# A change to a kernel

A Trainium2 kernel in raw Bass. Each change is traced through the code before it is run; then its result is given, and at the end why.

## The inputs

From the reference program:

~~~python
D_MODEL = 1024
BATCH = 1
SEQ = 1024
DEPTH = 1
N_META = 16
D_CONV = D_MODEL
CONV_WIDTH = 31
HG_HEADS = 8
HG_DK = 128
HG_DV = D_MODEL // HG_HEADS
D_HK = HG_HEADS * HG_DK
D_HV = HG_HEADS * HG_DV
CHUNK = 64
EPS = 1e-6
SPLIT_SIZES = (D_CONV, D_CONV, D_CONV, D_HK, D_HK, D_HV, D_HV, D_MODEL, D_MODEL)
D_IN = D_CONV * 3 + D_HK * 2 + D_HV * 2 + D_MODEL * 2
_first_inputs = first_inputs
_narrow_inputs = first_inputs
LEFT_CHUNKS = 8
BAND = (LEFT_CHUNKS + 1) * CHUNK
ATT_HEAD_DIM = 64
ATT_HEADS = D_MODEL // 128
ATT_WIDTH = ATT_HEADS * ATT_HEAD_DIM
REL_CLIP = 128
CONV_CH = D_MODEL // 4
CONV_K = 3
SG_WIDTH = D_MODEL // 4
SG_GROUPS = 4
SG_GROUP_DIM = SG_WIDTH // SG_GROUPS
SG_BLOCK = 128
GROUP_DIM = 64
MIX_WIDTH = ATT_WIDTH + CONV_CH + SG_WIDTH
N_GROUPS = MIX_WIDTH // GROUP_DIM
IN_WIDTH = 3 * ATT_WIDTH + 3 * CONV_CH + 2 * SG_WIDTH
D_FF = 4 * D_MODEL
_first_inputs_2 = second_inputs
_narrow_inputs_2 = second_inputs
D_MIX = D_MODEL
OFF_Q = 0
def setup_inputs(seed=0):
    out = dict(first_inputs(seed))
    for name, value in second_inputs(seed + 1).items():
        if name != "x":
            out[name + "_2"] = value
    for name, value in third_inputs(seed + 2).items():
        if name != "x":
            out[name + "_3"] = value
    return out
def setup_inputs(seed=0):
    import zlib
    import numpy as np
    out = dict(_drawn_inputs(seed))
    spreads = {}
    factors = {'rel_bias_2': 2.765}
    for name, (base, spread) in spreads.items():
        noise = np.random.default_rng([zlib.crc32(name.encode()), seed]).standard_normal(out[name].shape)
        drawn = base * np.exp(spread * noise) if base else spread * noise
        out[name] = __import__('jax').numpy.asarray(drawn.astype(out[name].dtype))
    for name, factor in factors.items():
        out[name] = (out[name] * factor).astype(out[name].dtype)
    return out
~~~

## The kernel

This version passes the check below. Parts that the changes do not touch are left out, as marked.

~~~python
from contextlib import ExitStack
import numpy as np
import concourse.bass as bass
from concourse import mybir
F = mybir.dt.float32
FR = mybir.dt.float32r
I32 = mybir.dt.int32
ACT = mybir.ActivationFunctionType
ALU = mybir.AluOpType
AX = mybir.AxisListType.X
ADD, SUB, MUL, MAX, MIN = ALU.add, ALU.subtract, ALU.mult, ALU.max, ALU.min
COPY, SQUARE, EXP, SQRT = ACT.Copy, ACT.Square, ACT.Exp, ACT.Sqrt
# ... lines 13 to 15 left out
KT = 8
META = 16
TM = T + META
TAPS = 31
HIST = TAPS - 1
EPS = 1e-6
# ... lines 22 to 26 left out
BAND = 640
# ... lines 28 to 43 left out
    CONSTS[_name] = (_n, _w)
    _n += _w
NCONST = _n
# ... lines 47 to 60 stand in the diff
DOWN_FIRST = ((0, 0), (0, 1), (0, 2), (1, 0), (1, 1), (1, 2), (0, 3), (1, 3))
class Signal:
    def __init__(self, sem, at, draft):
        self.sem, self.at, self.draft, self.n = sem, at, draft, 0
    def tick(self, *key, by=1):
        self.n += by
        assert not self.draft or key not in self.at, key
        self.at[key] = self.n
        return self.sem, by
# ... lines 70 to 80 left out
class Signals:
    def __init__(self, new):
# ... lines 83 to 86 left out
        self.hi, self.lo = new("weight_hi"), new("weight_lo")
        self.gemm, self.h_used = new("product_done"), new("tile_used")
        self.h_hi, self.h_lo_v, self.h_lo_p = new("tile_hi"), new("tile_lo_dve"), new("tile_lo_pool")
        self.ev, self.ev_v = new("evacuated_act"), new("evacuated_dve")
# ... lines 91 to 96 stand in the diff
        self.cv_pe, self.cv_act, self.cv_dve = new("conv_products"), new("conv_act"), new("conv_dve")
        self.sp_pe, self.sp_act, self.sp_dve = new("spatial_products"), new("spatial_act"), new("spatial_dve")
        self.gn_pe, self.gn_act, self.gn_dve = new("group_sums"), new("group_act"), new("group_dve")
        self.at_pe, self.at_act, self.at_dve = new("attention_products"), new("attention_act"), new("attention_dve")
        self.sc_dve = new("short_conv_dve")
        self.ml_act, self.ml_dve = new("mlp_hi"), new("mlp_dve")
# ... lines 103 to 113 left out
    def of(self, *key):
        return self.at[key]
# ... lines 116 to 127 left out
    def add(self, job):
        self.jobs.append(job)
        return job
# ... lines 131 to 136 left out
def pause(n):
    for _ in range(n):
        yield
# ... lines 140 to 145 left out
def flat(ap):
    return ap.rearrange("p a b -> p (a b)")
# ... lines 148 to 152 left out
def fp(ap):
    return ap.bitcast(F)
def program(nc, A, tables, draft):
    ctx = ExitStack()
    def new(name):
        return Signal(ctx.enter_context(nc.semaphore(name)), tables.setdefault(name, {}), draft)
# ... lines 159 to 161 left out
    raw = sb("raw", [P, 2, KT * 128])
    wh = sb("wh", [P, 2, KT * 128], FR)
    wl = sb("wl", [P, 2, KT * 128], FR)
    hh = sb("hh", [P, KT, TM], FR)
    hl = sb("hl", [P, KT, TM], FR)
    vec = sb("vec", [P, NVEC])
    cst = sb("cst", [P, NCONST])
    rr = sb("rr", [P, 2, 9])
    gmix = sb("gmix", [P, 8])
    O = X = MX = Y = B0 = sb("B0", [P, KT, T])
    psum = ctx.enter_context(nc.psum_tensor("psum", [P, 8, 512], F))
# ... lines 173 to 202 left out
    with ExitStack() as s:
# ... lines 204 to 207 left out
        bias = sb("bias", [P, 2, BAND], F, s)
# ... lines 209 to 227 left out
    with ExitStack() as s:
# ... lines 229 to 233 left out
        row = sb("row", [4, 2, T], F, s)
# ... lines 235 to 246 left out
    with ExitStack() as s:
        xc = sb("xc", [P, 8, T], F, s)
    with ExitStack() as s:
        hdh3 = sb("hdh3", [P, 4, T], FR, s)
        hdl3 = sb("hdl3", [P, 4, T], FR, s)
        t7 = sb("t7", [P, 6, T], F, s)
        R7 = sb("R7", [P, T], F, s)
        acc7 = sb("acc7", [P, T], F, s)
# ... lines 255 to 258 left out
    def V(name, i=0, n=1):
        return vec[:, VECS[name][0] + i:VECS[name][0] + i + n]
# ... lines 261 to 263 left out
    ident, ones = C("ident"), C("ones")
# ... lines 265 to 268 left out
    pairs = Banks([psum[:, 0:2, :], psum[:, 2:4, :]])
    head = Banks([psum[:, 4, :]])
    aux = Banks([psum[:, 5, :], psum[:, 6, :], psum[:, 7, :]])
    S, TL, PT, OUT = psum[:, 4:6, :], psum[:, 5, 0:128], psum[:, 6, :], psum[:, 7, :]
# ... lines 273 to 280 left out
        return c.gemm(i, 1 if i in DOWN else 0)
# ... lines 282 to 285 left out
    def side_of(ap, hf):
        return ap[:, hf * 512:(hf + 1) * 512]
    def on_pool(ver, k):
        return k in GP_TILES and (ver, k) != ("mix", 5)
# ... lines 290 to 299 left out
                sg[:, 1, 0:T], av[:, 0, 0:T])[m]
    def up_buf(tmp6, u):
        return tmp6[:, 3 + u % 3, :]
# ... lines 303 to 310 stand in the diff
        return n, 128 * (i % 8 + 1) - n
    taps = flat(psum[:, 6:8, :])
    KEEP_X = (6, 7, 4, 5, 0, 1, 2, 3)
# ... lines 314 to 318 left out
    def tensor():
        pe = nc.tensor
        side = Side()
        def grab(ring, key, until):
            x, old = ring.take(key, until)
# ... lines 324 to 331 stand in the diff
                lead = [(hd[:, 0:HEAD], 0, HEAD)]
                groups = [parts, lead] if first else [parts + lead]
            else:
                groups = [[(pr[:, j, :], off + j * 512, 512) for j in halves]]
            for g in groups:
                for n, (w, x) in enumerate(((a, xh), (b, xh), (a, xl))):
                    for out, c0, width in g:
                        ins = pe.matmul(out, w, x[:, k, c0:c0 + width], start=first and n == 0, stop=final and n == 2)
            return ins
# ... lines 341 to 347 stand in the diff
                ins = three(pr, hd, i, k, k, k == 0, k == KT - 1, hh, hl, META)
                if last and k < KT - 1:
                    ins.then_inc(*c.h_used.tick(i, k))
                if k < KT - 1:
                    side.turn()
            ins.then_inc(*c.gemm.tick(i, 0))
# ... lines 354 to 360 stand in the diff
                ins = three(pr, None, i, k, k, k == 0, k == KT - 1, hh, hl, META, (hf,))
                if k < KT - 1:
                    side.turn()
            ins.then_inc(*c.gemm.tick(i, 0))
            side.turn()
        def duo(i, ver, untils, lead=None, order=tuple(range(KT))):
            prs, hds = [None, None], [None, None]
            for e, n in duo_steps():
                k = order[n]
                if n == 0:
# ... lines 371 to 377 stand in the diff
                if n == KT - 1:
                    ins.then_inc(*c.gemm.tick(i + e, 0))
                side.turn()
        def token_sums(st, acc, off=0, meta=False):
            x = grab(aux, ("tok", st), c.root(st))
            for n in range(8):
                ins = pe.matmul(x[:, n:n + 1], acc[:, off + n * 128:off + (n + 1) * 128], ones[:, 0:1],
                                start=True, stop=True)
            if meta:
                ins = pe.matmul(x[0:META, 8:9], acc[:, 0:META], ones[:, 0:1], start=True, stop=True)
            ins.then_inc(*c.tok.tick(st))
        def spread(st, slot, meta=False):
# ... lines 390 to 410 left out
        def half_spread(st, hf, slot, x):
            for n in range(4):
                a = 4 * hf + n
                ins = pe.matmul(x[:, n * 128:(n + 1) * 128], rr[:, slot, a:a + 1].to_broadcast([P, P]), ident,
                                start=True, stop=True)
            ins.then_inc(*c.bc.tick(st, hf, slot))
# ... lines 417 to 619 left out
        def attention(j):
# ... lines 621 to 629 left out
            for n in range(19):
                m = n - 3
                if n < 16:
                    hd, i = n // 8, n % 8
                    nk, k0 = keys(n)
                    lo = 64 * hd
# ... lines 636 to 661 left out
                if 0 <= n - 2 < 16:
                    m2 = n - 2
# ... lines 664 to 718 left out
        pe.wait_ge(*c.acc_v("n5", 7))
# ... lines 720 to 722 left out
        def mlp(base, xh, xl):
            for g in range(8):
                for k in range(4):
# ... lines 726 to 741 stand in the diff
                                pe.wait_ge(*c.ml_dve("lo", base, k, 1))
                            else:
                                pe.wait_ge(*c.ml_dve("lo", base, 4 * g + k))
                        ins = three(prs[e], None, i, k, 4 * e + k, k == 0, k == 3, xh, xl, 0)
# ... lines 746 to 879 left out
        for hf in range(2):
# ... lines 881 to 883 left out
            side.add(rest("v1", hf))
        for hf in range(2):
            for u in range(4):
# ... lines 887 to 917 stand in the diff
            side.drain()
# ... lines 919 to 925 stand in the diff
        half_spread("v2", 1, 1, x[:, 1, :])
    def scalar():
        se = nc.scalar
        side = Side()
        done = [0]
        def split(n):
            while done[0] <= min(n, NSLAB - 1):
                i = done[0]
                done[0] += 1
                s = i % 2
                se.wait_ge(*c.weight_in[s](i))
                if i >= 2:
                    se.wait_ge(*spent(i - 2))
                se.activation(wh[:, s, :], raw[:, s, :], COPY).then_inc(*c.hi.tick(i))
# ... lines 940 to 955 left out
        def high(ver, k, src, ready, c0=META, n=T):
# ... lines 957 to 960 left out
        def roots(st, slot, func, meta=False, **kw):
            se.wait_ge(*c.tok(st))
            x, r = aux.of("tok", st), rr[:, slot, :]
            if meta:
                se.activation(r[0:META, 8:9], x[0:META, 8:9], func, **kw)
            se.activation(r[:, 0:8], x[:, 0:8], func, **kw).then_inc(*c.root.tick(st))
        def rows(st, R, meta=False):
# ... lines 968 to 980 left out
        for k in range(KT):
            se.wait_ge(*c.loaded("x", k))
            dst = acc0[:, :] if k == 0 else sq0[:, (k - 1) % 2, :]
# ... lines 984 to 1234 left out
        se.activation(ra, ra, SQRT, bias=EPS).then_inc(*c.root.tick("o1", "sqrt"))
        se.wait_ge(*c.inv("o2", "mean"))
        se.activation(rb, rb, SQRT, bias=EPS).then_inc(*c.root.tick("o2", "sqrt"))
# ... lines 1238 to 1268 left out
        def attention(j):
# ... lines 1270 to 1274 left out
            for n in range(19):
                m = n - 3
                yield
                if 0 <= n - 2 < 16:
                    m2 = n - 2
# ... lines 1280 to 1365 left out
        for m in range(8):
# ... lines 1367 to 1373 left out
            dst = acc5[:, :] if m == 0 else t5[:, (m - 1) % 3, :]
# ... lines 1375 to 1379 left out
        def mlp(base, ver, tmp6, xh, after=None):
            for g in range(8):
                for k in range(4):
# ... lines 1383 to 1391 left out
                    elif TWICE[base] and u < 7:
                        se.wait_ge(*c.ml_dve("lo", base, 3, 1))
                    elif u >= 3:
                        se.wait_ge(*c.ml_dve("lo", base, u - 3))
                    q = up_buf(tmp6, u)
                    se.activation(q, flat(pairs.of(i, 0)), ACT.Relu).then_inc(*c.ev.tick("up", base, u))
                    se.wait_ge(*c.ml_dve("sq", base, u))
# ... lines 1399 to 1407 stand in the diff
                        after(2 * j + 1)
            if not TWICE[base]:
                split(down_at(base, 7, 3) + 2)
        def square_n6(m):
            se.wait_ge(*c.ev_v("dn", MLP2, 7, m))
            if m >= 4:
                se.wait_ge(*c.acc_v("n6", m - 3))
            dst = acc5[:, :] if m == 0 else t5[:, (6 + m) % 3, :]
# ... lines 1416 to 1482 left out
        def pooled(g):
            for j in range(2):
                se.wait_ge(*c.pl_pe(g, j))
                se.activation(Y[:, 4 + g, j * 512:(j + 1) * 512], aux.of("py", g, j), COPY,
                              scale=V("pscale", g)).then_inc(*c.ev.tick("py", g, j))
# ... lines 1488 to 1505 left out
        high("cat", 3, Y[:, 3, :], c.ms_dve("y", 3, 1))
        pooled(POOLS[3])
# ... lines 1508 to 1517 stand in the diff
            se.activation(r, r, SQRT, bias=LN_EPS).then_inc(*c.root.tick(st, hf))
# ... lines 1519 to 1555 stand in the diff
            if 4 * hf + u > 5:
                se.wait_ge(*c.ml_dve("lo", MLP3, u - 2, 0))
            se.activation(up_half(t7, u, hf), pairs.of(MLP3 + 4 * hf + u, 0)[:, hf, :],
                          ACT.Relu).then_inc(*c.ev.tick("up", MLP3, u, hf))
        def up_high(u, hf):
            se.wait_ge(*c.ml_dve("sq", MLP3, u, hf))
            se.activation(side_of(hdh3[:, u, :], hf), up_half(t7, u, hf), COPY).then_inc(*c.ml_act.tick("hi", MLP3, u, hf))
        todo = ((), (0, 1), (2, 3, 4), (5, 6, 7))
# ... lines 1564 to 1569 left out
        for u in range(4):
            split(MLP3 + 4 + u + 1)
            up_high(u, 0)
            relu_half(u, 1)
            if u:
# ... lines 1575 to 1609 stand in the diff
        def low(ver, k, src, c0=META, n=T):
            if on_pool(ver, k):
                return
            ve.wait_ge(*c.h_hi(ver, k))
            ve.tensor_tensor(hl[:, k, c0:c0 + n], src, fp(hh[:, k, c0:c0 + n]), SUB).then_inc(*c.h_lo_v.tick(ver, k))
        def inverse(st, slot, meta=False):
# ... lines 1616 to 1645 left out
        ve.tensor_tensor(lbv[:, 0, :], lbv[:, 1, :], lbv[:, 2, :], ADD).then_inc(*c.small.tick("sum"))
# ... lines 1647 to 1684 left out
        def hgrn(h):
# ... lines 1686 to 1689 left out
            def keep(lv):
                m = masks[:, lv:lv + 1, :].to_broadcast([P, 4, 128])
                for g in range(2):
                    dst, src = chunks(Ab[:, g * 512:(g + 1) * 512], 4), chunks(aux.of("A", h, lv, g), 4)
# ... lines 1694 to 1790 left out
            def add(k):
                ve.wait_ge(*c.sq("cs", k))
                if k > 1:
                    ve.wait_ge(*c.acc_v("cs", k - 1))
                ve.tensor_tensor(accc[:, :], accc[:, :], tmp[:, (23 + k) % 3, :], ADD).then_inc(*c.acc_v.tick("cs", k))
# ... lines 1796 to 1887 left out
        for n, st in enumerate(("o1", "o2")):
# ... lines 1889 to 2004 left out
                    ve.tensor_tensor(osq, oh, oh, MUL).then_inc(*c.at_dve.tick("sq", j, hd))
# ... lines 2006 to 2028 left out
        for m in range(2):
# ... lines 2030 to 2038 left out
            for n in (1, 2):
                ve.wait_ge(*c.sc_dve("tap", m, n - 1))
                key = ("tap", m, 1) if n == 1 else ("c", m)
# ... lines 2042 to 2078 left out
            ve.tensor_tensor(q, q, q, MUL).then_inc(*c.ml_dve.tick("sq", base, u, *hf))
            ve.wait_ge(*c.ml_act("hi", base, u, *hf))
            ve.tensor_tensor(xl, q, fp(xh), SUB).then_inc(*c.ml_dve.tick("lo", base, u, *hf))
        def mlp(base, tmp6, xh, xl, after=None):
            if TWICE[base]:
                for u, hf in ((0, 0), (1, 0), (0, 1), (2, 0), (1, 1), (3, 0), (2, 1), (3, 1)):
                    up(base, u, up_half(tmp6, u, hf), side_of(xh[:, u, :], hf), side_of(xl[:, u, :], hf), hf)
            for g in range(8):
                for k in range(4):
                    u = 4 * g + k
# ... lines 2089 to 2106 stand in the diff
                ve.wait_ge(*c.sq("n6", m - 1))
                if m > 2:
                    ve.wait_ge(*c.acc_v("n6", m - 2))
                ve.tensor_tensor(acc5[:, :], acc5[:, :], t5[:, (5 + m) % 3, :], ADD).then_inc(*c.acc_v.tick("n6", m - 1))
# ... lines 2111 to 2157 left out
        def mlstm(h):
# ... lines 2159 to 2204 left out
            for n in range(8):
                x, dn, hn = aux.of("h", h, n), den[:, 1, n:n + 1], h3[:, n * 128:(n + 1) * 128]
                ve.wait_ge(*c.ms_pe("h", h, n))
                ve.tensor_scalar(dn, x[:, 128:129], -1.0, None, MUL).then_inc(*c.ms_dve.tick("minus", h, n))
# ... lines 2209 to 2240 left out
        for h in range(4):
            s = h % 2
            for n, (m, dst) in enumerate(((h, q3[:, s, :]), (4 + h, k3[:, s, :]))):
# ... lines 2244 to 2250 left out
                for t in range(1, 4):
                    ve.wait_ge(*c.ms_dve("tap", h, n, t - 1))
                    key = ("tap", h, n, t) if t < 3 else ("cv", h, n)
# ... lines 2254 to 2281 left out
                ve.tensor_tensor(q[:, w:], src[:, w:], src[:, 0:T - w], ADD).then_inc(*c.pl_dve.tick("sum", g, t))
# ... lines 2283 to 2300 left out
        def add_up(st, m, hf, first):
            if m == first + 1:
                ve.tensor_tensor(side_of(sums, hf), side_of(X[:, first, :], hf), side_of(X[:, m, :], hf),
                                 ADD).then_inc(*c.acc_v.tick(st, "sum", m, hf))
            elif m > first:
                ve.wait_ge(*c.acc_v(st, "sum", m - 1, hf))
                key = (st, "sum", hf) if m == 7 else (st, "sum", m, hf)
                ve.tensor_tensor(side_of(sums, hf), side_of(sums, hf), side_of(X[:, m, :], hf),
# ... lines 2309 to 2320 stand in the diff
            ve.wait_ge(*c.tok(st, hf))
            ve.tensor_scalar(d, x[:, 0:4], 1.0 / 1024, None, MUL).then_inc(*c.inv.tick(st, hf, "mean"))
            ve.wait_ge(*c.inv(st, hf, "mean"))
            ve.tensor_tensor(r, d, d, MUL).then_inc(*c.inv.tick(st, hf, "square"))
            ve.wait_ge(*c.inv(st, hf, "square"))
            ve.scalar_tensor_tensor(r, x[:, 4:8], 1.0 / 1024, r, MUL, SUB).then_inc(*c.inv.tick(st, hf, "var"))
            ve.wait_ge(*c.root(st, hf))
            ve.reciprocal(r, r).then_inc(*c.inv.tick(st, hf))
        def half_norm(st, k, hf, g):
            x = side_of(X[:, k, :], hf)
            rows = [aux.of("row", st, hf, z) if (st, hf) != ("v2", 1) else pairs.of("row", st, hf)[:, z, :]
                    for z in range(2)]
            ve.wait_ge(*c.bc(st, hf, 0))
            ve.tensor_tensor(x, x, rows[0], SUB).then_inc(*c.nrm.tick(st, "mean", k, hf))
            ve.wait_ge(*c.nrm(st, "mean", k, hf))
            ve.wait_ge(*c.bc(st, hf, 1))
            ve.scalar_tensor_tensor(x, x, V(g, k), rows[1], MUL, MUL).then_inc(*c.nrm.tick(st, k, hf))
        def half_low(ver, k, hf):
            if on_pool(ver, k):
# ... lines 2340 to 2352 stand in the diff
        def less_mean(m):
            ve.wait_ge(*c.loaded("xc", m))
            ve.scalar_tensor_tensor(xc[:, m, :], xc[:, m, :], ALPHA, R7[:, :], MUL, SUB).then_inc(*c.nrm.tick("m1", m))
        def half_evac(m, hf):
            ve.wait_ge(*c.gemm(OUT3 + 4 * hf + m, 0))
            ve.tensor_tensor(side_of(X[:, m, :], hf), side_of(xc[:, m, :], hf), pairs.of(OUT3 + 4 * hf + m, 0)[:, hf, :],
                             ADD).then_inc(*c.ev_v.tick("x3", m, hf))
            ve.wait_ge(*c.ev_v("x3", m, hf))
            if m == 4:
                ve.wait_ge(*c.acc_v("v1", "sum", 3))
                ve.tensor_tensor(side_of(sums, hf), side_of(sums, hf), side_of(X[:, 4, :], hf),
                                 ADD).then_inc(*c.acc_v.tick("v1", "sum", 4, hf))
            else:
                add_up("v1", m, hf, 2)
        first_evac(0)
# ... lines 2368 to 2396 stand in the diff
            half_evac(m, 1)
            if m > 4:
                add_square("v1", m - 1, 1)
            for k in todo[m]:
# ... lines 2401 to 2405 left out
        half_stats("v1", 1)
        for k in range(KT):
            half_norm("v1", k, 1, "ln1_g")
            if k:
# ... lines 2410 to 2457 stand in the diff
        done = [0]
        def split(n):
            while done[0] <= min(n, NSLAB - 1):
                i = done[0]
# ... lines 2462 to 2468 stand in the diff
        def duo(i):
            split(i + 1)
# ... lines 2471 to 2474 left out
        def low(ver, k, src, c0=META, n=T):
# ... lines 2476 to 2608 left out
        def half_low(ver, k, hf):
            a = META + 512 * hf
            gp.wait_ge(*c.h_hi(ver, k, hf))
            gp.tensor_tensor(hl[:, k, a:a + 512], side_of(X[:, k, :], hf), fp(hh[:, k, a:a + 512]),
                             SUB).then_inc(*c.h_lo_p.tick(ver, k, hf))
        duo(OUT3)
# ... lines 2615 to 2633 stand in the diff
        done = [0]
        def fetch(n):
            while done[0] <= min(n, NSLAB - 1):
# ... lines 2637 to 2643 stand in the diff
            if before:
                sp.wait_ge(*before)
            sp.dma_start(out, in_).then_inc(*s.tick(*key, by=16))
        def store(key, out, in_):
# ... lines 2648 to 2779 left out
        for hf in range(2):
# ... lines 2781 to 2892 left out
    bias = I["rel_bias_2"][0][:, rel]
# ... lines 2894 to 2911 left out
def kernel(**inputs):
# ... lines 2913 to 2917 left out
    for draft in (True, False):
        nc = bacc.Bacc("TRN2", target_bir_lowering=False, num_devices=1)
        A = {n: nc.dram_tensor("in_" + n, arrays["in_" + n].shape, F, kind="ExternalInput").ap() for n in _INS}
        A["out"] = nc.dram_tensor("out_y", [KT, P, T], F, kind="ExternalOutput").ap()
# ... lines 2922 to 2925 left out
~~~

## The check

Each version is built for the chip and then run in the instruction-level simulator with its race detector on. The run must end, and the outputs must be finite and agree with the reference within bounds. A version can fail by a data race, a semaphore race, a deadlock, NaN or inf, wrong values, a read of memory that it has not written, or a refusal by the build. The simulator fills memory that was never written with NaN and refuses most reads of bytes that still belong to an earlier tile. The race detector takes semaphore waits and drains, with what follows from them, as order. Queue order serves between TensorE's matmuls and transposes, except in the row-tile case below; on another engine it does not order a compute instruction's write after an earlier compute instruction's read, whatever the distance. It also counts as data races, when nothing orders them, two engines on one PSUM bank and 32-partition quadrant, reads included; two matmuls from different row tiles of one tiling mode into one bank and quadrant; and two Pool instructions in which different Q7 cores both read or both write the same 16 partitions, the cores being counted from each operand's start partition. A wait on an engine's compute instruction covers its earlier compute instructions. Most reads of SBUF or PSUM bytes last written under another tensor's name are refused, padding included.

## Change 1, to the kernel above

~~~diff
--- before.py
+++ after.py
@@ -47,14 +47,14 @@
 HGRN, GATE, CONV, GATE_C, REC, CNV, OUT1 = 0, 24, 32, 64, 72, 80, 88
 SGU, QKV, SHORT, OUT2, MLP2 = 96, 100, 112, 118, 126
 GATES3, HEADS3, POOL3, OUT3, MLP3 = 190, 191, 207, 211, 223
-NSLAB = 295
-WEIGHTS = (list(range(219)) + list(range(215, 223)) + list(range(219, 283)) + list(range(279, 283)))
+NSLAB = 294
+WEIGHTS = (list(range(219)) + list(range(215, 223)) + list(range(219, 283)) + list(range(280, 283)))
 TWICE = {MLP2: 0, MLP3: 4}
 def up_at(base, u):
     return base + (TWICE[base] if u > 3 else 0) + 8 * (u // 4) + u % 4
 def down_at(base, g, j):
     return base + TWICE[base] + 8 * g + 4 + j
-DOWN = {down_at(m, g, j) for m in (MLP2, MLP3) for g in range(8) for j in range(4)} | set(range(NSLAB - 4, NSLAB))
+DOWN = {down_at(m, g, j) for m in (MLP2, MLP3) for g in range(8) for j in range(4)} | set(range(NSLAB - 3, NSLAB))
 BEFORE = {"rec": 71, "cnv": 79, "mrg": 87, "nx2": 95, "mix": 117, "ff2": 125, "nx3": 185, "cat": 210}
 GP_TILES = (3, 5, 7)
 DOWN_REST = tuple((e, k) for e in range(2) for k in range(4))
@@ -91,6 +91,7 @@
         self.sq, self.acc_v, self.acc_p = new("squares"), new("sums_dve"), new("sums_pool")
         self.tok, self.root, self.inv = new("token_sums"), new("token_roots"), new("token_inverses")
         self.bc, self.row, self.nrm = new("rows_spread"), new("rows_kept"), new("normed")
+        self.nrm_p = new("normed_pool")
         self.small = new("small_vectors")
         self.hg_pe, self.hg_act = new("hgrn_products"), new("hgrn_act")
         self.hg_dve, self.hg_pool = new("hgrn_dve"), new("hgrn_differences")
@@ -303,8 +304,8 @@
     def up_half(tmp6, u, hf):
         n = 4 * hf + u
         return side_of(tmp6[:, 3 + n % 6 // 2, :], n % 2)
-    def sq_half(m, hf):
-        return side_of(t7[:, m % 2, :], hf)
+    def square_of(m):
+        return t7[:, (0, 0, 1, 3, 4, 5, 0, 1)[m], :] if m else acc7[:, :]
     sums = t7[:, 2, :]
     def keys(i):
         n = min(BAND, 128 * (i % 8 + 1))
@@ -324,8 +325,12 @@
             if old:
                 pe.wait_ge(*old)
             return x
+        split_in = set()
         def three(pr, hd, i, k, kw, first, final, xh, xl, off, halves=(0, 1)):
             s = i % 2
+            if (i, kw // 4) not in split_in:
+                split_in.add((i, kw // 4))
+                pe.wait_ge(*c.lo(i, kw // 4))
             a, b = wh[:, s, kw * 128:(kw + 1) * 128], wl[:, s, kw * 128:(kw + 1) * 128]
             if hd is not None:
                 parts = [(pr[:, j, 0:REST], HEAD + j * REST, REST) for j in range(2)]
@@ -341,7 +346,6 @@
         def gemm(i, until, lead=None, ready=None, last=False):
             pr = grab(pairs, (i, 0), until)
             hd = grab(head, (i,), lead) if lead else None
-            pe.wait_ge(*c.lo(i))
             for k in range(KT):
                 if ready:
                     pe.wait_ge(*low_done(ready, k))
@@ -354,7 +358,6 @@
             side.turn()
         def gemm_half(i, hf, until, ver=None):
             pr = grab(pairs, (i, 0), until)
-            pe.wait_ge(*c.lo(i))
             for k in range(KT):
                 if ver:
                     pe.wait_ge(*low_done(ver, k, hf))
@@ -371,7 +374,6 @@
                     prs[e] = grab(pairs, (i + e, 0), untils[e])
                     if e == 0 and lead:
                         hds[0] = grab(head, (i,), lead)
-                    pe.wait_ge(*c.lo(i + e))
                 if e == 0:
                     pe.wait_ge(*low_done(ver, k))
                 ins = three(prs[e], hds[e], i + e, k, k, n == 0, n == KT - 1, hh, hl, META)
@@ -726,16 +728,12 @@
                     u = 4 * g + k
                     if u > 3 or (u > 1 and not TWICE[base]):
                         gemm(up_at(base, u), c.ev("up", base, u), last=(u == 31 and base == MLP2))
-                if g == 7 and TWICE[base]:
-                    continue
-                for j in range(4):
+                for j in range(1 if g == 7 and TWICE[base] else 4):
                     i = down_at(base, g, j)
                     prs = [None, None]
                     for e, k in DOWN_FIRST if j == 0 else DOWN_REST:
                         if k == 0:
                             prs[e] = grab(pairs, (i, e), c.ev_v("dn", base, g, 2 * j + e))
-                            if e == 0:
-                                pe.wait_ge(*c.lo(i))
                         if j == 0 and e == 0:
                             if g == 0 and TWICE[base]:
                                 pe.wait_ge(*c.ml_dve("lo", base, k, 0))
@@ -887,31 +885,22 @@
                 gemm_half(MLP3 + 4 * hf + u, hf, c.ev("up", MLP3, u, hf), "ff3" if u == 0 else None)
             side.drain()
         mlp(MLP3, hdh3, hdl3)
-        def early_mean(hf):
-            yield from pause(2 if hf else 12)
-            x = grab(aux, ("tok", "m2", hf), c.root("m2", hf))
-            pe.wait_ge(*c.acc_v("m2", hf))
-            for n in range(4):
-                a = hf * 512 + n * 128
-                ins = pe.matmul(x[:, n:n + 1], sums[:, a:a + 128], ones[:, 0:1], start=True, stop=True)
-            ins.then_inc(*c.tok.tick("m2", hf))
+        def early_mean():
+            yield from pause(5)
+            pe.wait_ge(*c.acc_v("m2"))
+            token_sums("m2", sums)
             yield from pause(2)
-            x = grab(aux, ("row", "m2", hf), c.nrm("m2", 3, hf))
-            pe.wait_ge(*c.root("m2", hf))
-            half_spread("m2", hf, 0, x)
+            pe.wait_ge(*c.root("m2"))
+            for hf in range(2):
+                half_spread("m2", hf, 0, grab(aux, ("row", "m2", hf), c.nrm("m2", 1 if hf else 7, hf)))
+        side.add(early_mean())
         for hf in range(2):
-            side.add(early_mean(hf))
-            for j in range(4):
-                i = down_at(MLP3, 7, j) + 4 * hf
-                for e, k in DOWN_FIRST if j == 0 else DOWN_REST:
+            for j in range(1, 4):
+                i = down_at(MLP3, 7, j) + 3 * hf
+                for e, k in DOWN_REST:
                     if k == 0:
                         x = grab(pairs, (i, e), c.ev_v("dn", MLP3, 7, 2 * j + e, hf))
-                        prs = [x, None] if e == 0 else [prs[0], x]
-                        if e == 0:
-                            pe.wait_ge(*c.lo(i))
-                    if j == 0 and e == 0 and hf == 0:
-                        pe.wait_ge(*c.ml_dve("lo", MLP3, 28 + k))
-                    ins = three(prs[e], None, i, k, 4 * e + k, k == 0, k == 3, hdh3, hdl3, 0, (hf,))
+                    ins = three(x, None, i, k, 4 * e + k, k == 0, k == 3, hdh3, hdl3, 0, (hf,))
                     if k == 3:
                         ins.then_inc(*c.gemm.tick(i, e))
                     side.turn()
@@ -919,7 +908,7 @@
             if hf == 0:
                 side.add(rest("v2", 0))
         half_sums("v2", 1, grab(pairs, ("tok", "v2", 1), c.inv("v2", 1, "var"))[:, 0, :])
-        x = grab(pairs, ("row", "v2", 1), c.nrm("v2", 7, 1))
+        x = grab(pairs, ("row", "v2", 1), c.nrm("v2", 5, 1))
         pe.wait_ge(*c.inv("v2", 1, "mean"))
         half_spread("v2", 1, 0, x[:, 0, :])
         pe.wait_ge(*c.inv("v2", 1))
@@ -1399,9 +1388,7 @@
                     if g:
                         se.wait_ge(*c.gemm(down_at(base, g - 1, 3), 1))
                     se.activation(xh[:, k, :], q, COPY).then_inc(*c.ml_act.tick("hi", base, u))
-                if g == 7 and TWICE[base]:
-                    continue
-                for j in range(4):
+                for j in range(1 if g == 7 and TWICE[base] else 4):
                     split(down_at(base, g, j) + 1)
                     if g == 7 and after:
                         after(2 * j)
@@ -1508,10 +1495,9 @@
         high("cat", 4, Y[:, 4, :], c.ev("py", 0, 1))
         def half_square(st, m, hf, ready):
             se.wait_ge(*ready)
-            if m > 2:
-                se.wait_ge(*(c.acc_p(st, m - 2, hf) if st == "v2" else c.acc_v("v1", "square", *((m - 2, hf) if m > 5 else (3,)))))
-            dst = sq_half(m, hf) if m else side_of(acc7, hf)
-            se.activation(dst, side_of(X[:, m, :], hf), SQUARE).then_inc(*c.sq.tick(st, m, hf))
+            if m > 5:
+                se.wait_ge(*(c.acc_v(st, "square", m - 5, hf) if st == "v2" else c.acc_v(st, "square", m - 5)))
+            se.activation(side_of(square_of(m), hf), side_of(X[:, m, :], hf), SQUARE).then_inc(*c.sq.tick(st, m, hf))
         def half_root(st, hf):
             r = rr[:, 1, 4 * hf:4 * hf + 4]
             se.wait_ge(*c.inv(st, hf, "var"))
@@ -1519,37 +1505,45 @@
         def half_high(k, hf):
             x, a = side_of(X[:, k, :], hf), META + 512 * hf
             se.wait_ge(*c.nrm("v1", k, hf))
-            se.activation(x, x, ACT.Identity, bias=V("ln1_b", k)).then_inc(*c.ev.tick("v1", k, hf))
-            se.wait_ge(*c.ev("v1", k, hf))
-            se.activation(hh[:, k, a:a + 512], x, COPY).then_inc(*c.h_hi.tick("ff3", k, hf))
+            if on_pool("ff3", k):
+                se.activation(x, x, ACT.Identity, bias=V("ln1_b", k)).then_inc(*c.ev.tick("v1", k, hf))
+                se.wait_ge(*c.ev("v1", k, hf))
+                se.activation(hh[:, k, a:a + 512], x, COPY).then_inc(*c.h_hi.tick("ff3", k, hf))
+            else:
+                se.activation(hh[:, k, a:a + 512], x, ACT.Identity, bias=V("ln1_b", k)).then_inc(*c.h_hi.tick("ff3", k, hf))
+        def offset(k):
+            if on_pool("ff3", k):
+                se.wait_ge(*c.ev("v1", k, 1))
+            else:
+                for hf in range(2):
+                    se.wait_ge(*c.h_lo_v("ff3", k, hf))
+                se.activation(X[:, k, :], X[:, k, :], ACT.Identity, bias=V("ln1_b", k)).then_inc(*c.ev.tick("v1", k))
         duo(OUT3)
         split(OUT3 + 3)
         roots("m1", 0, COPY, scale=1.0 / 256)
         rows("m1", R7)
         split(OUT3 + 4)
-        for k in range(3):
-            se.wait_ge(*c.nrm("m1", k))
-            dst = t7[:, k % 2, :] if k else acc7[:, :]
-            se.activation(dst, X[:, k, :], SQUARE).then_inc(*c.sq.tick("v1", k))
-        for m in range(4, 8):
+        for k, ready in ((0, c.nrm("m1", 0)), (1, c.nrm("m1", 1)), (2, c.ev_v("x3", 2))):
+            se.wait_ge(*ready)
+            se.activation(square_of(k), X[:, k, :], SQUARE).then_inc(*c.sq.tick("v1", k))
+        split(OUT3 + 5)
+        se.wait_ge(*c.ev_v("x3", 3))
+        se.activation(square_of(3), X[:, 3, :], SQUARE).then_inc(*c.sq.tick("v1", 3))
+        for m in range(5, 8):
             split(OUT3 + m + 1)
-            if m == 4:
-                se.wait_ge(*c.ev_v("x3", 3))
-                se.wait_ge(*c.acc_v("v1", "square", 1))
-                se.activation(t7[:, 1, :], X[:, 3, :], SQUARE).then_inc(*c.sq.tick("v1", 3))
-            else:
-                half_square("v1", m - 1, 0, c.ev_v("x3", m - 1, 0))
+            half_square("v1", m - 1, 0, c.ev_v("x3", m - 1, 0))
+        half_square("v1", 7, 0, c.ev_v("x3", 7, 0))
         split(OUT3 + 9)
-        half_square("v1", 7, 0, c.ev_v("x3", 7, 0))
         half_root("v1", 0)
-        todo = {5: (0, 1, 2), 6: (3, 4, 5), 7: (6, 7)}
+        todo = {5: (0, 1), 6: (2, 3, 4), 7: (5, 6)}
         for m in range(5, 8):
             split(OUT3 + m + 5)
             half_square("v1", m - 1, 1, c.ev_v("x3", m - 1, 1))
             for k in todo[m]:
                 half_high(k, 0)
+        half_square("v1", 7, 1, c.ev_v("x3", 7, 1))
         split(MLP3 + 1)
-        half_square("v1", 7, 1, c.ev_v("x3", 7, 1))
+        half_high(7, 0)
         half_root("v1", 1)
         def relu_half(u, hf):
             se.wait_ge(*c.gemm(MLP3 + 4 * hf + u, 0))
@@ -1575,35 +1569,49 @@
                 up_high(u - 1, 1)
         up_high(3, 1)
         split(MLP3 + 9)
+        for k in range(KT):
+            offset(k)
         mlp(MLP3, "ff3", t7, hdh3)
-        def early_mean(hf):
-            r, x = rr[:, 0, 4 * hf:4 * hf + 4], aux.of("tok", "m2", hf)
-            se.wait_ge(*c.tok("m2", hf))
-            se.activation(r, x[:, 0:4], COPY, scale=1.0 / 256).then_inc(*c.root.tick("m2", hf))
         def last_offset(k, hf):
             x = side_of(X[:, k, :], hf)
             se.wait_ge(*c.nrm("v2", k, hf))
             se.activation(x, x, ACT.Identity, bias=V("ln2_b", k)).then_inc(*c.ev.tick("v2", k, hf))
-        for hf in range(2):
-            i = down_at(MLP3, 7, 0) + 4 * hf
-            split(i + 1)
-            if hf:
-                half_root("v2", 0)
-            split(i + 2)
-            early_mean(hf)
-            for m in range(8):
-                if m in (0, 3):
-                    split(i + 3 + m // 3)
-                half_square("v2", m, hf, c.ev_v("dn", MLP3, 7, m, hf) if m > 3 else c.nrm("m2", m, hf))
-                if hf and m > 5:
-                    for k in (2 * m - 12, 2 * m - 11):
-                        last_offset(k, 0)
-            split(i + 5)
-        for k in range(4, 8):
+        i = down_at(MLP3, 7, 0)
+        split(i + 2)
+        roots("m2", 0, COPY, scale=1.0 / 256)
+        split(i + 3)
+        for k in (0, 1):
+            half_square("v2", k, 0, c.nrm("m2", k, 0))
+        split(i + 4)
+        half_square("v2", 2, 0, c.nrm("m2", 2, 0))
+        for m in (3, 4, 5):
+            half_square("v2", m, 0, c.ev_v("dn", MLP3, 7, m, 0))
+        split(i + 5)
+        half_square("v2", 6, 0, c.ev_v("dn", MLP3, 7, 6, 0))
+        half_square("v2", 7, 0, c.ev_v("dn", MLP3, 7, 7, 0))
+        half_root("v2", 0)
+        for k in (0, 1):
+            half_square("v2", k, 1, c.nrm("m2", k, 1))
+        split(i + 6)
+        for m in range(2, 7):
+            half_square("v2", m, 1, c.ev_v("dn", MLP3, 7, m, 1))
+            if m > 3:
+                last_offset(m - 4, 0)
+        last_offset(3, 0)
+        half_square("v2", 7, 1, c.ev_v("dn", MLP3, 7, 7, 1))
+        last_offset(4, 0)
+        half_root("v2", 1)
+        for z in range(2):
+            se.wait_ge(*c.bc("v2", 1, z))
+            se.activation(side_of(R7, z), pairs.of("row", "v2", 1)[:, z, :], COPY).then_inc(*c.row.tick("v2", z))
+        for k in (5, 6, 7):
             last_offset(k, 0)
-        half_root("v2", 1)
-        for k in range(KT):
+        for k in range(6):
             last_offset(k, 1)
+        for k in (6, 7):
+            x = side_of(X[:, k, :], 1)
+            se.wait_ge(*c.nrm_p("v2", k))
+            se.activation(x, x, ACT.Identity, scale=V("ln2_g", k), bias=V("ln2_b", k)).then_inc(*c.ev.tick("v2", k, 1))
     def vector():
         ve = nc.vector
         side = Side()
@@ -2089,18 +2097,17 @@
                     if u < TWICE[base]:
                         continue
                     up(base, u, up_buf(tmp6, u), xh[:, k, :], xl[:, k, :])
-                if g == 7 and TWICE[base]:
-                    continue
-                for m in range(8):
+                for m in range(2 if g == 7 and TWICE[base] else 8):
                     i, e = down_at(base, g, m // 2), m % 2
                     ve.wait_ge(*c.gemm(i, e))
                     if g == 0 and base == MLP3:
+                        ve.wait_ge(*(c.ev("v1", m, 1) if on_pool("ff3", m) else c.ev("v1", m)))
                         ve.scalar_tensor_tensor(X[:, m, :], X[:, m, :], ALPHA, flat(pairs.of(i, e)), MUL,
                                                 ADD).then_inc(*c.ev_v.tick("dn", base, g, m))
                     else:
                         ve.tensor_tensor(X[:, m, :], X[:, m, :], flat(pairs.of(i, e)),
                                          ADD).then_inc(*c.ev_v.tick("dn", base, g, m))
-                    if g == 7:
+                    if g == 7 and after:
                         after(m)
         def add_square(m):
             if m >= 2:
@@ -2309,12 +2316,15 @@
                                  ADD).then_inc(*c.acc_v.tick(*key))
         def add_square(st, m, hf):
             ve.wait_ge(*c.sq(st, m, hf))
-            if st == "v2":
-                ve.wait_ge(*c.acc_p(st, m - 1, hf))
-            elif m > 4:
+            if m > (4 if st == "v1" else 1):
                 ve.wait_ge(*c.acc_v(st, "square", m - 1, hf))
             key = (st, hf) if m == 7 else (st, "square", m, hf)
-            ve.tensor_tensor(side_of(acc7, hf), side_of(acc7, hf), sq_half(m, hf), ADD).then_inc(*c.acc_v.tick(*key))
+            ve.tensor_tensor(side_of(acc7, hf), side_of(acc7, hf), side_of(square_of(m), hf), ADD).then_inc(*c.acc_v.tick(*key))
+        def last_value(hf):
+            ve.wait_ge(*c.acc_p("v2", 6, hf))
+            ve.wait_ge(*c.ev_v("dn", MLP3, 7, 7, hf))
+            ve.tensor_tensor(side_of(sums, hf), side_of(sums, hf), side_of(X[:, 7, :], hf),
+                             ADD).then_inc(*c.acc_v.tick("v2", "sum", hf))
         def half_stats(st, hf):
             x = aux.of("tok", st, hf) if (st, hf) != ("v2", 1) else pairs.of("tok", st, hf)[:, 0, :]
             d, r = (rr[:, z, 4 * hf:4 * hf + 4] for z in range(2))
@@ -2340,13 +2350,17 @@
                 return
             ve.wait_ge(*c.h_hi(ver, k, hf))
             a = META + 512 * hf
-            ve.tensor_tensor(hl[:, k, a:a + 512], side_of(X[:, k, :], hf), fp(hh[:, k, a:a + 512]),
-                             SUB).then_inc(*c.h_lo_v.tick(ver, k, hf))
+            ve.scalar_tensor_tensor(hl[:, k, a:a + 512], side_of(X[:, k, :], hf), V("ln1_b", k), fp(hh[:, k, a:a + 512]),
+                                    ADD, SUB).then_inc(*c.h_lo_v.tick(ver, k, hf))
         def first_evac(m):
             ve.wait_ge(*c.gemm(OUT3 + m, 0))
             ve.wait_ge(*c.loaded("xc", m))
             ve.scalar_tensor_tensor(X[:, m, :], xc[:, m, :], ALPHA, flat(pairs.of(OUT3 + m, 0)), MUL,
                                     ADD).then_inc(*c.ev_v.tick("x3", m))
+        def evac(m):
+            ve.wait_ge(*c.gemm(OUT3 + m, 0))
+            ve.wait_ge(*c.nrm("m1", m))
+            ve.tensor_tensor(X[:, m, :], xc[:, m, :], flat(pairs.of(OUT3 + m, 0)), ADD).then_inc(*c.ev_v.tick("x3", m))
         def off_mean(k):
             ve.wait_ge(*c.ev_v("x3", k))
             ve.tensor_tensor(X[:, k, :], X[:, k, :], R7[:, :], SUB).then_inc(*c.nrm.tick("m1", k))
@@ -2368,29 +2382,28 @@
         first_evac(1)
         ve.wait_ge(*c.ev_v("x3", 1))
         ve.tensor_tensor(acc7[:, :], X[:, 0, :], X[:, 1, :], ADD).then_inc(*c.acc_v.tick("m1"))
-        first_evac(2)
         ve.wait_ge(*c.row("m1", 1))
-        for k in range(3):
-            off_mean(k)
-        less_mean(3)
-        less_mean(4)
-        ve.wait_ge(*c.gemm(OUT3 + 3, 0))
-        ve.wait_ge(*c.nrm("m1", 3))
-        ve.tensor_tensor(X[:, 3, :], xc[:, 3, :], flat(pairs.of(OUT3 + 3, 0)), ADD).then_inc(*c.ev_v.tick("x3", 3))
-        for m in (5, 6, 7):
+        less_mean(2)
+        evac(2)
+        off_mean(0)
+        off_mean(1)
+        for m in range(3, 8):
             less_mean(m)
+        evac(3)
         ve.wait_ge(*c.ev_v("x3", 3))
         ve.tensor_tensor(sums, X[:, 2, :], X[:, 3, :], ADD).then_inc(*c.acc_v.tick("v1", "sum", 3))
         for k in (1, 2, 3):
             ve.wait_ge(*c.sq("v1", k))
             if k > 1:
                 ve.wait_ge(*c.acc_v("v1", "square", k - 1))
-            ve.tensor_tensor(acc7[:, :], acc7[:, :], t7[:, k % 2, :], ADD).then_inc(*c.acc_v.tick("v1", "square", k))
-            half_evac(3 + k, 0)
-        ve.wait_ge(*c.acc_v("v1", "square", 3))
-        half_evac(7, 0)
+            ve.tensor_tensor(acc7[:, :], acc7[:, :], square_of(k), ADD).then_inc(*c.acc_v.tick("v1", "square", k))
         for m in range(4, 8):
-            add_square("v1", m, 0)
+            half_evac(m, 0)
+            if m == 4:
+                ve.wait_ge(*c.acc_v("v1", "square", 3))
+            else:
+                add_square("v1", m - 1, 0)
+        add_square("v1", 7, 0)
         half_stats("v1", 0)
         todo = {4: (0, 1, 2), 5: (3, 4, 5), 6: (6, 7), 7: ()}
         for m in range(4, 8):
@@ -2410,48 +2423,89 @@
                 half_low("ff3", k - 1, 1)
         half_low("ff3", 7, 1)
         def last_sums(m, hf):
-            i, x = down_at(MLP3, 7, m // 2) + 4 * hf, side_of(X[:, m, :], hf)
+            i, x = down_at(MLP3, 7, m // 2) + 3 * hf, side_of(X[:, m, :], hf)
             ve.wait_ge(*c.gemm(i, m % 2))
-            if m > 3:
+            if m > 2 or hf:
                 ve.wait_ge(*c.nrm("m2", m, hf))
             ve.tensor_tensor(x, x, pairs.of(i, m % 2)[:, hf, :], ADD).then_inc(*c.ev_v.tick("dn", MLP3, 7, m, hf))
         def less_mean_2(k, hf):
             x = side_of(X[:, k, :], hf)
             ve.wait_ge(*c.bc("m2", hf, 0))
+            if (k, hf) == (2, 0):
+                ve.wait_ge(*c.ev_v("dn", MLP3, 7, 2, 0))
             ve.tensor_tensor(x, x, aux.of("row", "m2", hf), SUB).then_inc(*c.nrm.tick("m2", k, hf))
+        def last_rows(hf):
+            return [aux.of("row", "v2", 0, z) if hf == 0 else pairs.of("row", "v2", 1)[:, z, :] for z in range(2)]
+        def minus(k, hf):
+            x = side_of(X[:, k, :], hf)
+            ve.wait_ge(*c.bc("v2", hf, 0))
+            ve.tensor_tensor(x, x, last_rows(hf)[0], SUB).then_inc(*c.nrm.tick("v2", "mean", k, hf))
+        def times(k, hf):
+            x = side_of(X[:, k, :], hf)
+            ve.wait_ge(*c.nrm("v2", "mean", k, hf))
+            ve.wait_ge(*c.bc("v2", hf, 1))
+            ve.scalar_tensor_tensor(x, x, V("ln2_g", k), last_rows(hf)[1], MUL, MUL).then_inc(*c.nrm.tick("v2", k, hf))
         mlp(MLP3, t7, hdh3, hdl3)
-        for hf in range(2):
-            last_sums(0, hf)
-            last_sums(1, hf)
-            ve.wait_ge(*c.ev_v("dn", MLP3, 7, 1, hf))
-            ve.tensor_tensor(side_of(sums, hf), side_of(X[:, 0, :], hf), side_of(X[:, 1, :], hf),
-                             ADD).then_inc(*c.acc_v.tick("m2", hf))
-            if hf:
-                half_stats("v2", 0)
-            last_sums(2, hf)
-            last_sums(3, hf)
-            for k in (4, 5, 6, 7, 0, 1):
-                less_mean_2(k, hf)
-            last_sums(4, hf)
-            less_mean_2(2, hf)
-            less_mean_2(3, hf)
-            ve.wait_ge(*c.nrm("m2", 3, hf))
-            add_up("v2", 3, hf, 2)
-            ve.wait_ge(*c.ev_v("dn", MLP3, 7, 4, hf))
-            add_up("v2", 4, hf, 2)
-            for m in (5, 6, 7):
-                last_sums(m, hf)
-                ve.wait_ge(*c.ev_v("dn", MLP3, 7, m, hf))
-                add_up("v2", m, hf, 2)
-                if hf:
-                    half_norm("v2", 2 * m - 10, 0, "ln2_g")
-                    half_norm("v2", 2 * m - 9, 0, "ln2_g")
-            add_square("v2", 7, hf)
-        half_norm("v2", 6, 0, "ln2_g")
-        half_norm("v2", 7, 0, "ln2_g")
+        ve.wait_ge(*c.ev_v("dn", MLP3, 7, 1))
+        ve.tensor_tensor(sums, X[:, 0, :], X[:, 1, :], ADD).then_inc(*c.acc_v.tick("m2"))
+        last_sums(2, 0)
+        for k in (3, 2, 4, 0, 1, 5):
+            less_mean_2(k, 0)
+            if k == 2:
+                last_sums(3, 0)
+        last_sums(4, 0)
+        less_mean_2(6, 0)
+        less_mean_2(7, 0)
+        ve.wait_ge(*c.nrm("m2", 7, 0))
+        ve.wait_ge(*c.tok("m2"))
+        add_square("v2", 1, 0)
+        last_sums(5, 0)
+        add_square("v2", 2, 0)
+        for k in (2, 3, 4):
+            less_mean_2(k, 1)
+        last_sums(6, 0)
+        add_square("v2", 3, 0)
+        add_square("v2", 4, 0)
+        for k in (5, 6, 7):
+            less_mean_2(k, 1)
+        add_square("v2", 5, 0)
+        last_sums(7, 0)
+        last_value(0)
+        add_square("v2", 6, 0)
+        add_square("v2", 7, 0)
+        half_stats("v2", 0)
+        less_mean_2(0, 1)
+        less_mean_2(1, 1)
+        last_sums(2, 1)
+        minus(0, 0)
+        minus(1, 0)
+        add_square("v2", 1, 1)
+        last_sums(3, 1)
+        times(0, 0)
+        times(1, 0)
+        add_square("v2", 2, 1)
+        for m in (4, 5, 6):
+            last_sums(m, 1)
+            minus(m - 2, 0)
+            times(m - 2, 0)
+            add_square("v2", m - 1, 1)
+        minus(5, 0)
+        last_sums(7, 1)
+        last_value(1)
+        add_square("v2", 6, 1)
+        add_square("v2", 7, 1)
+        times(5, 0)
+        minus(6, 0)
         half_stats("v2", 1)
-        for k in range(KT):
-            half_norm("v2", k, 1, "ln2_g")
+        times(6, 0)
+        minus(7, 0)
+        times(7, 0)
+        for k in range(6):
+            minus(k, 1)
+            if k > 1:
+                times(k - 2, 1)
+        times(4, 1)
+        times(5, 1)
     def gpsimd():
         gp = nc.gpsimd
         side = Side()
@@ -2462,7 +2516,9 @@
                 done[0] += 1
                 s = i % 2
                 gp.wait_ge(*c.hi(i))
-                gp.tensor_tensor(wl[:, s, :], raw[:, s, :], fp(wh[:, s, :]), SUB).then_inc(*c.lo.tick(i))
+                for p in range(2):
+                    a = slice(p * 512, (p + 1) * 512)
+                    gp.tensor_tensor(wl[:, s, a], raw[:, s, a], fp(wh[:, s, a]), SUB).then_inc(*c.lo.tick(i, p))
         def slab(i):
             split(i + 1)
             side.turn(KT)
@@ -2615,19 +2671,40 @@
         for hf in range(2):
             split(OUT3 + 4 * hf + 11)
             half_low("ff3", 3, hf)
+            half_low("ff3", 5, hf)
             split(OUT3 + 4 * hf + 12)
-            half_low("ff3", 5, hf)
             half_low("ff3", 7, hf)
-        for hf in range(2):
-            i = down_at(MLP3, 7, 0) + 4 * hf
-            for k in range(1, 7):
-                if k in (1, 3):
-                    split(i + 3 + k // 3)
-                gp.wait_ge(*c.sq("v2", k, hf))
-                if k > 1:
-                    gp.wait_ge(*c.acc_p("v2", k - 1, hf))
-                gp.tensor_tensor(side_of(acc7, hf), side_of(acc7, hf), sq_half(k, hf),
-                                 ADD).then_inc(*c.acc_p.tick("v2", k, hf))
+        def add_value(m, hf):
+            gp.wait_ge(*c.ev_v("dn", MLP3, 7, m, hf))
+            gp.wait_ge(*c.acc_p("v2", m - 1, hf))
+            gp.tensor_tensor(side_of(sums, hf), side_of(sums, hf), side_of(X[:, m, :], hf),
+                             ADD).then_inc(*c.acc_p.tick("v2", m, hf))
+        def last_norm(k):
+            x = side_of(X[:, k, :], 1)
+            for z, op in ((0, SUB), (1, MUL)):
+                gp.wait_ge(*c.row("v2", z))
+                if z:
+                    gp.wait_ge(*c.nrm_p("mean", k))
+                gp.tensor_tensor(x, x, side_of(R7, z), op).then_inc(*c.nrm_p.tick(*(("v2", k) if z else ("mean", k))))
+        def first_values(hf):
+            gp.wait_ge(*(c.ev_v("dn", MLP3, 7, 3, hf)))
+            gp.wait_ge(*c.nrm("m2", 2, hf))
+            gp.wait_ge(*c.root("m2"))
+            gp.tensor_tensor(side_of(sums, hf), side_of(X[:, 2, :], hf), side_of(X[:, 3, :], hf),
+                             ADD).then_inc(*c.acc_p.tick("v2", 3, hf))
+        i = down_at(MLP3, 7, 0)
+        split(i + 3)
+        first_values(0)
+        add_value(4, 0)
+        split(i + 4)
+        add_value(5, 0)
+        add_value(6, 0)
+        split(i + 6)
+        first_values(1)
+        for m in (4, 5, 6):
+            add_value(m, 1)
+        last_norm(6)
+        last_norm(7)
     def sync():
         sp = nc.sync
         side = Side()
@@ -2637,7 +2714,7 @@
                 i = done[0]
                 done[0] += 1
                 if i >= 2:
-                    sp.wait_ge(*c.lo(i - 2))
+                    sp.wait_ge(*c.lo(i - 2, 1))
                 sp.dma_start(raw[:, i % 2, :], A["wts"][WEIGHTS[i]]).then_inc(*c.weight_in[i % 2].tick(i, by=16))
         def load(key, out, in_):
             s, before = c.loads.turn()
~~~

### Trace

1. Hunks in order.
- Constants: `NSLAB` 294, tail `range(280, 283)`, `DOWN` last 3 slabs.
- New semaphore `nrm_p`.
- `square_of(m)`: `t7` rows 0, 1, 3, 4, 5, 0, 1 for m=1..7, `acc7` for m=0.
- PE: `c.lo(i, kw // 4)` wait moves into `three`; four `c.lo(i)` waits go; g=7 runs j=0 whole; one `early_mean`; tail j=1..3; `("row","v2",1)` released on `nrm("v2",5,1)`.
- ACT: squares, `half_high`, `offset`, tail rewritten, copies into `R7`.
- DVE: `mlp` waits, `add_square`, `last_value`, `half_low` with bias, `evac`, tail rewritten.
- Pool: `wl` split in two halves, `add_value`, `last_norm`, `first_values`.
- SP: waits `c.lo(i - 2, 1)`.

2. Slabs. 219+8+64+3 = 294 entries. `down_at(MLP3,7,0)` = 223+4+56+4 = 287. Indices 227..290 map to 219..282, so 288..290 hold 280..282 and 291..293 repeat them. `+ 3 * hf` gives 291..293, the `DOWN` tail. The counts agree.

3. Weight split. `kw // 4` = 0 covers columns 0:512, 1 covers 512:1024, matching `a`. Both Pool halves follow `c.hi(i)`, which followed `spent(i - 2)`. They touch disjoint columns. The SP wait on half 1 covers half 0, so `raw` is free.

4. `v1` squares. Is a `t7` row rewritten under a reader? Only m=6 (row 0) and m=7 (row 1) reuse rows, and they wait `acc_v("v1","square",1)` and `(…,2)`, the whole-width readers. The `acc7` write for k=0 follows `roots("m1")`, hence `tok("m1")`. Closed.

5. `offset(k)` overwrites `X[:, k]` after `h_lo_v("ff3", k, hf)` for both halves; the ACT read in `half_high` precedes those ticks through `h_hi`. DVE g=0 waits `c.ev("v1", m)` or `c.ev("v1", m, 1)`. The `h_lo_v` ticks come before DVE's `mlp`, so no cycle forms. `hl` = x + b − `hh`, consistent with the new `hh`.

6. DVE `mlp`, g=7: m=0,1 tick `("dn",MLP3,7,m)`. `sums = X0 + X1` waits the m=1 tick. The mean now spans all tokens: `token_sums` 8 columns, `roots` into `rr[:,0,0:8]`, scale 1/256 for two tiles of 128.

7. PE tail with real turns. Each slab has 8 steps, each ending in `side.turn()`. `early_mean` pauses 5 turns, so `token_sums("m2")` falls near step 6 of slab 288 and the spreads near step 8. Pair grabs alternate over two slots: (287,0), (287,1), (288,0), (288,1). (288,0) waits the release of (287,0), DVE m=0. (289,0) waits `ev_v(…,2,0)`, (289,1) waits `ev_v(…,3,0)`. `last_sums(3,0)` follows `less_mean_2(3,0)`, which needs `bc("m2",0,0)`, issued before (289,1). `root("m2")` on ACT follows `split(289)`, needing `spent(287)`, already issued. No cycle. The body of `Side.turn` is left out.

8. Mean subtraction, half 0. m=2: `last_sums(2,0)`, then `less_mean_2(2,0)` waits `ev_v(…,2,0)`. m=3..7: subtract, then `last_sums` waits `nrm("m2", m, 0)`. Do writes to X0, X1 follow the `sums` read? `bc` follows `root`, `tok`, `acc_v("m2")`, so yes. Half 1: m=2..7 subtract first, `last_sums` waits `nrm`; k=0,1 subtract once. `half_square` readiness keys match the last writer of each tile.

9. `sums`. `first_values` overwrites a half after `root("m2")`, which covers PE's read. The chain `acc_p` 3→4→5→6 orders Pool against itself; `last_value` waits `acc_p(…,6,hf)`. Only tiles 2..7 are summed, correct since tiles 0,1 total zero after the shift.

10. `v2` squares in rows 3, 4, 5, which are also `up_buf` rows. Their last readers are the DVE `lo` for u=29..31, issued before the `ev_v("dn",…,m,0)` ticks that the squares wait on. m=6 waits `("v2","square",1,hf)`, m=7 waits `(…,2,hf)`; both keys are ticked. `add_square("v2",1,hf)` waits `sq(1)`, covering the `acc7` write `sq(0)`. Closed.

11. `rr[:,0]` in `half_stats("v2",0)`: does the write to columns 0:4 follow PE's spread read? DVE waited `bc("m2",1,0)` earlier, and `tok("v2",0)` comes later on PE. Ordered.

12. `aux` ring of four banks: `tok m2`, `row m2 0`, `row m2 1`, then from `rest("v2",0)` the token sums and two rows. The token sums take the fourth bank, released by `nrm("v1",7,1)`. Row z=0 reuses the `tok m2` bank, released by `root("m2")`, the last reader. Row z=1 reuses `row m2 0`, released by `nrm("m2",7,0)`, the last `less_mean_2` of half 0. DVE reaches that before `half_stats("v2",0)`, hence before `times(0,0)`. `rest` is left out.

13. Half 1 tail against `rest`. `last_sums(2,1)` needs `gemm(291,0)`; `minus(0,0)` needs `bc("v2",0,0)`; `last_sums(3,1)` needs `gemm(291,1)`; `times(0,0)` needs `bc("v2",0,1)`. PE blocks on (292,0) until `last_sums(2,1)`, on (292,1) until `last_sums(3,1)`, so the z=0 spread must be issued within 12 turns, and z=1 before (293,0), within 16. The pauses in `rest` are not printed.

14. New reader of the last row pair. PE writes `x[:, 0, :]` and `x[:, 1, :]` of `pairs.of("row","v2",1)`, one whole bank each, ticking `bc("v2",1,0)` and `bc("v2",1,1)`. ACT now runs, for z=0,1: `se.wait_ge(*c.bc("v2", 1, z))`, then a `COPY` from `[:, z, :]`, all 128 partitions, ticking `row("v2", z)`. DVE `minus(k, 1)` waits only `c.bc("v2", 1, 0)` and reads `last_rows(1)[0]`, the same bank, all four quadrants.

15. Does any wait chain put the ACT copy z=0 before `minus(0,1)`? DVE's preceding waits: `half_stats("v2",1)` waits `root("v2",1)`, ticked by `half_root`, which ACT issues before the copies. `times(6,0)`, `minus(7,0)`, `times(7,0)` wait on `nrm` and `bc`. `bc("v2",1,0)` follows `inv(…,"mean")`, not the copy. No DVE line waits `c.row("v2", z)`; only Pool's `last_norm` does.

16. The reverse order? The copy z=0 waits `bc("v2",1,0)`; ACT's earlier waits are `inv("v2",1,"var")`, `nrm("v2",4,0)` and `ev_v(…,7,1)`, all ticked before `minus(0,1)`. The copy z=1 waits `bc("v2",1,1)`, after `inv("v2",1)`, also earlier than any `minus(k,1)` or `times(k,1)`. ACT's first wait on those is `last_offset(0,1)`, after both copies. Two engines read one bank and quadrant unordered, on both banks. The Trainium skill, "PSUM — Partial Sum Buffer", states that a ScalarE read beside a VectorE read of one bank and quadrant raises a collision, and the check counts it as a data race.

17. Remaining places. The `R7` overwrite follows DVE's `v1` reads through the `inv` waits. `last_norm` has SBUF operands only, legal on Pool, and waits `row("v2", z)`, which follows the half-1 squares and `last_value(1)`. The final activation gives g·x + b after `nrm_p`.

18. Weighing. The missing order in steps 14 to 16 holds on every schedule, since no semaphore links the ACT copies with `minus(k,1)` and `times(k,1)`. A deadlock from step 13 would come earlier but rests on unprinted pauses, with ample turns. The forecast is a data race, a PSUM bank conflict on the `("row","v2",1)` pair.

Verdict before the run: it fails with a data race (chance of passing: 4 in 100).

### Result

The version failed with a data race.

~~~text
PsumBankConflict: PSUM bank conflict (core 0): DVE READ(psum) and the earlier Activation READ(psum) both use PSUM bank 0, partitions 0-31, and nothing orders them: the earlier instruction is Activation instruction #1254 and engine DVE is only synchronized with Activation instructions through #1253.
Prior Instruction I-21500 : ACT Activation wait:S[rows_spread]>=26 out=[dt.float32@R7_set:[[1024, 128], [1, 512]]] in=[dt.float32@psum_set:[[4096, 128], [1, 512]], 0, 1, 0] func=ActivationFunctionType.Copy  update:S[rows_kept]++1
Current Instruction I-25616 : DVE TensorTensor wait:S[rows_spread]>=26 out=[dt.float32@B0_set+512:[[8192, 128], [1, 512]]] in=[dt.float32@B0_set+512:[[8192, 128], [1, 512]], dt.float32@psum_set:[[4096, 128], [1, 512]]] op=AluOpType.subtract  update:S[normed]++1
~~~

## Trying a fix

Steps 14 to 16 found it. The prior instruction, Activation #1254, is the `R7` copy at z=0; the current one is `minus(0, 1)`. Both wait only `rows_spread` >= 26 and read bank 0. Bank 1 has the same slip between copy z=1 and `times(k, 1)`, so each needs its `row("v2", z)`.

~~~diff
--- before.py
+++ after.py
@@ -2440,4 +2440,6 @@
             x = side_of(X[:, k, :], hf)
             ve.wait_ge(*c.bc("v2", hf, 0))
+            if hf:
+                ve.wait_ge(*c.row("v2", 0))
             ve.tensor_tensor(x, x, last_rows(hf)[0], SUB).then_inc(*c.nrm.tick("v2", "mean", k, hf))
         def times(k, hf):
@@ -2445,4 +2447,6 @@
             ve.wait_ge(*c.nrm("v2", "mean", k, hf))
             ve.wait_ge(*c.bc("v2", hf, 1))
+            if hf:
+                ve.wait_ge(*c.row("v2", 1))
             ve.scalar_tensor_tensor(x, x, V("ln2_g", k), last_rows(hf)[1], MUL, MUL).then_inc(*c.nrm.tick("v2", k, hf))
         mlp(MLP3, t7, hdh3, hdl3)
~~~

Each ACT copy now completes before DVE first reads its bank, so both pairs are ordered. No cycle forms: ACT reaches the copies after `root("v2", 1)` and `nrm("v2", 4, 0)`, and the spreads need only DVE's half-1 statistics, all issued before `minus(0, 1)`. The `row` ticks all come from ACT in order. The remaining risk is a later race that the first message hid, around `last_norm` or the left-out stores; it looks small. Chance of passing: 88 in 100.

The patched version passed the check.

The run confirms that the two waits leave no race and no deadlock in the simulator; the patched version was not run on a chip. The patch cures the fault. It gives up the overlap of ACT's copies with DVE's first reads of the same banks; both readers and the Pool norms stay. The spreads need more than DVE's half-1 statistics: their pair must also be released by `last_sums(7, 1)`, which DVE issues before `minus(0, 1)` as well, so still no cycle forms. No message named the z=1 bank and no run tested its wait alone. The printed code shows no further place to mend.

## Why change 1 failed

The check and the Trainium skill, "PSUM — Partial Sum Buffer", give the rule: two engines must not touch one bank and quadrant unordered, reads included. In the kernel before the change only DVE's `half_norm` read the rows spread into this pair of banks, and the wait on the matmul's tick was then enough.

On a chip the result could be wrong if the two reads overlap in time (not run): the page reports status 1004 and wrong data for overlapping ScalarE and VectorE reads, and no wait in the failing version keeps the two reads apart.

The trace in hindsight. Steps 14 to 16 decided it, and they hold. The deadlock doubt of step 13 is settled: the patched version leaves those lines as they are and ends. The second conflict of step 16, on the z=1 bank, is ordered in the patched version by the wait on `c.row("v2", 1)`. Steps 7, 12 and 13 rested on left-out lines (`Side.turn`, `rest`); step 3 used `spent`, whose definition is left out.

To carry over. When a change adds a read of a PSUM tile on another engine, list every other engine that reads or writes the same bank and quadrant while the tile is in use, and look for an order between each such access and the new read, by a wait or by what follows from other waits; a common wait on the matmul's tick does not order two readers against each other.
